# A change to a kernel

A Trainium2 kernel in Tile for eight cores. Each change is traced through the code before it is run; then its result is given, and at the end why.

## The inputs

From the reference program:

~~~python
D_MODEL = 1024
BATCH = 1
SEQ = 1024
DEPTH = 1
MEM_LEN = 256
MIX_WIDTH = D_MODEL
GDN_HEADS = 4
GDN_HEAD_DIM = 128
GDN_WIDTH = GDN_HEADS * GDN_HEAD_DIM
CFM_WIDTH = MIX_WIDTH - GDN_WIDTH
GDN_SHORT_CONV = 4
CHUNK = 64
CFM_KERNEL = 31
XATTN_HEADS = 4
XATTN_HEAD_DIM = D_MODEL // XATTN_HEADS
D_FF = 2816
FFN_CONV = 3
EPS = 1e-6
IN_COLS = 4 * GDN_WIDTH + 2 * GDN_HEADS + 2 * CFM_WIDTH
kernel_name = "hybrid_gdn_conformer_xattn_convffn"
_drawn_inputs = setup_float32
def setup_float32(seed: int = 0) -> dict:
    key = jax.random.key(0)
    ks = jax.random.split(key, 24)
    f32 = jnp.float32
    def nrm(k, shape, scale):
        return jax.random.normal(k, shape, f32) * scale
    x = nrm(ks[0], (BATCH, SEQ, D_MODEL), 1.0)
    mem = nrm(ks[1], (BATCH, MEM_LEN, D_MODEL), 1.0)
    norm_g = 1.0 + nrm(ks[2], (DEPTH, 6, D_MODEL), 0.05)
    w_in = nrm(ks[3], (DEPTH, D_MODEL, IN_COLS), D_MODEL ** -0.5)
    gdn_conv_w = nrm(ks[4], (DEPTH, GDN_SHORT_CONV, 3 * GDN_WIDTH), GDN_SHORT_CONV ** -0.5)
    gdn_a_log = jnp.log(jax.random.uniform(ks[5], (DEPTH, GDN_HEADS), f32, 1.0, 16.0))
    dt = jnp.exp(jax.random.uniform(ks[6], (DEPTH, GDN_HEADS), f32,
                                    math.log(1e-3), math.log(1e-1)))
    gdn_dt_bias = dt + jnp.log(-jnp.expm1(-dt))
    gdn_norm_g = 1.0 + nrm(ks[7], (DEPTH, GDN_HEAD_DIM), 0.05)
    cfm_dw_w = nrm(ks[8], (DEPTH, CFM_KERNEL, CFM_WIDTH), CFM_KERNEL ** -0.5)
    cfm_dw_b = nrm(ks[9], (DEPTH, CFM_WIDTH), 0.02)
    cfm_ln_g = 1.0 + nrm(ks[10], (DEPTH, CFM_WIDTH), 0.05)
    cfm_ln_b = nrm(ks[11], (DEPTH, CFM_WIDTH), 0.02)
    w_out = nrm(ks[12], (DEPTH, MIX_WIDTH, D_MODEL), MIX_WIDTH ** -0.5)
    mem_norm_g = 1.0 + nrm(ks[13], (DEPTH, D_MODEL), 0.05)
    xa_w_q = nrm(ks[14], (DEPTH, D_MODEL, D_MODEL), D_MODEL ** -0.5)
    xa_w_kv = nrm(ks[15], (DEPTH, D_MODEL, 2 * D_MODEL), D_MODEL ** -0.5)
    xa_w_o = nrm(ks[16], (DEPTH, D_MODEL, D_MODEL), D_MODEL ** -0.5)
    ffn_w_up = nrm(ks[17], (DEPTH, D_MODEL, 2 * D_FF), D_MODEL ** -0.5)
    ffn_conv_w = nrm(ks[18], (DEPTH, FFN_CONV, 2 * D_FF), FFN_CONV ** -0.5)
    ffn_conv_b = nrm(ks[19], (DEPTH, 2 * D_FF), 0.02)
    ffn_w_down = nrm(ks[20], (DEPTH, D_FF, D_MODEL), D_FF ** -0.5)
    return {"x": x, "mem": mem, "norm_g": norm_g, "w_in": w_in, "gdn_conv_w": gdn_conv_w,
            "gdn_a_log": gdn_a_log, "gdn_dt_bias": gdn_dt_bias, "gdn_norm_g": gdn_norm_g,
            "cfm_dw_w": cfm_dw_w, "cfm_dw_b": cfm_dw_b, "cfm_ln_g": cfm_ln_g, "cfm_ln_b": cfm_ln_b,
            "w_out": w_out, "mem_norm_g": mem_norm_g, "xa_w_q": xa_w_q, "xa_w_kv": xa_w_kv,
            "xa_w_o": xa_w_o, "ffn_w_up": ffn_w_up, "ffn_conv_w": ffn_conv_w,
            "ffn_conv_b": ffn_conv_b, "ffn_w_down": ffn_w_down}
def setup_float32(seed=0):
    import zlib
    import numpy as np
    out = dict(_drawn_inputs(seed))
    spreads = {}
    factors = {'cfm_ln_b': 4.841, 'ffn_conv_b': 4.067}
    for name, (base, spread) in spreads.items():
        noise = np.random.default_rng([zlib.crc32(name.encode()), seed]).standard_normal(out[name].shape)
        drawn = base * np.exp(spread * noise) if base else spread * noise
        out[name] = __import__('jax').numpy.asarray(drawn.astype(out[name].dtype))
    for name, factor in factors.items():
        out[name] = (out[name] * factor).astype(out[name].dtype)
    return out
def setup_inputs():
    return {k: jnp.asarray(v).astype(jnp.bfloat16) for k, v in setup_float32(0).items()}
~~~

## The kernel

This version passes the check below.

~~~python
import ml_dtypes
import numpy as np
import concourse.bass as bass
from concourse import mybir
AF = mybir.ActivationFunctionType
ALU = mybir.AluOpType
AX = mybir.AxisListType
BF = mybir.dt.bfloat16
F32 = mybir.dt.float32
G8 = [list(range(8))]
EPS = 1e-6
NEG = -30000.0
def input_shard_spec():
    return {}
def _const_bf():
    i = np.arange(128)
    blocks = [np.eye(128)]
    blocks.append(np.where(i[None, :] >= i[:, None], 0.0, NEG))
    for lv in range(7):
        s = 1 << lv
        same = (i[:, None] // (2 * s)) == (i[None, :] // (2 * s))
        lower = ((i[None, :] // s) % 2 == 1) & ((i[:, None] // s) % 2 == 0)
        m = (same & lower).astype(np.float64)
        blocks.append(-m if lv == 0 else m)
    return np.concatenate(blocks, axis=1).astype(ml_dtypes.bfloat16)
def _const_f32():
    i = np.arange(128)
    return np.concatenate([np.eye(128), (i[:, None] <= i[None, :]) * 1.0], axis=1).astype(np.float32)
def _const_core():
    t = np.zeros((8, 128, 2), np.float32)
    for c in range(8):
        t[c, :, 0] = 1.0 if c >= 4 else 0.0
        t[c, :, 1] = 1.0 if c >= 1 else 0.0
    return t
def kernel(tc, ins, outs):
    nc = tc.nc
    x = ins["x"][0]
    mem = ins["mem"][0]
    ng = ins["norm_g"][0]
    w_in = ins["w_in"][0].rearrange("(k p) c -> p k c", p=128)
    out = outs[0][0]
    pid_s = nc.sync.partition_id()
    hd_s = nc.sync.snap(pid_s % 4)
    hf_s = nc.sync.snap(pid_s // 4)
    pid_v = nc.vector.partition_id()
    hd_v = nc.vector.snap(pid_v % 4)
    hf_v = nc.vector.snap(pid_v // 4)
    prev_v = nc.vector.snap((pid_v + 7) % 8)
    V, S, P, T = nc.vector, nc.scalar, nc.gpsimd, nc.tensor
    D = nc.sync.dma_start
    DA = nc.scalar.dma_start
    import contextlib
    es = contextlib.ExitStack()
    with es:
        cst = es.enter_context(tc.sbuf_pool(name="cst", bufs=1))
        mid = es.enter_context(tc.sbuf_pool(name="mid", bufs=1))
        wp = es.enter_context(tc.sbuf_pool(name="wp", bufs=1))
        pP = es.enter_context(tc.psum_pool(name="pP", bufs=2))
        pC = es.enter_context(tc.psum_pool(name="pC", bufs=2))
        pN = es.enter_context(tc.psum_pool(name="pN", bufs=1))
        pS = es.enter_context(tc.psum_pool(name="pS", bufs=1))
        pF = es.enter_context(tc.psum_pool(name="pF", bufs=2))
        def mkps(pool, tag):
            def f(dt=F32):
                n = (512 if dt == F32 else 1024)
                return pool.tile([128, n], dt, name="ps" + tag, tag=tag)
            return f
        psP, psC, psN, psS, psF = mkps(pP, "P"), mkps(pC, "C"), mkps(pN, "N"), mkps(pS, "S"), mkps(pF, "F")
        s_send = mid.tile([128, 128], BF, name="s_send")
        s_recv = mid.tile([128, 8, 128], BF, name="s_recv")
        o_send = mid.tile([128, 8, 128], BF, name="o_send")
        o_recv = mid.tile([128, 8, 128], BF, name="o_recv")
        kv_send = mid.tile([128, 512], BF, name="kv_send")
        kv_all = mid.tile([128, 8, 512], BF, name="kv_all")
        hl_send = mid.tile([128, 16], BF, name="hl_send")
        hl_recv = mid.tile([128, 8, 16], BF, name="hl_recv")
        cctx = tc.collective(
            replica_groups=G8,
            shared_outs=[s_recv[:], o_recv[:], kv_all[:], hl_recv[:]],
            sems=4,
        )
        cc = cctx.__enter__()
        sem_s, sem_o, sem_kv, sem_hl = cc.sems
        cb = cst.tile([128, 9 * 128], BF, name="cb")
        cf = cst.tile([128, 256], F32, name="cf")
        cm = cst.tile([128, 2], F32, name="cm")
        cbd = nc.inline_tensor(_const_bf(), name="cbd")
        cfd = nc.inline_tensor(_const_f32(), name="cfd")
        cmd = nc.inline_tensor(_const_core(), name="cmd")
        ident = cb[:, 0:128]
        identf = cf[:, 0:128]
        Uf = cf[:, 128:256]
        dgc2 = wp.tile([128, 2, 31, 128], BF, name="dgc2", tag="C")
        w_q = wp.tile([128, 8, 1024], BF, name="w_q", tag="B")
        w_out = wp.tile([128, 8, 1024], BF, name="w_out", tag="A")
        epool = tc.sbuf_pool(name="early", bufs=1)
        ep = epool.__enter__()
        w_cfm = ep.tile([128, 8, 1024], BF, name="w_cfm")
        w_a = ep.tile([128, 8, 512], BF, name="w_a")
        w_ab = ep.tile([128, 8, 8], BF, name="w_ab")
        xt = [ep.tile([128, 1024], BF, name=f"xt{n}", tag="xt", bufs=4) for n in range(4)]
        xh = ep.tile([32, 1024], BF, name="xh")
        rows1 = ep.tile([124, 128], BF, name="rows1")
        rows2 = ep.tile([12, 128], BF, name="rows2")
        rowsg = ep.tile([8, 128], BF, name="rowsg")
        rows2b = ep.tile([37, 128], BF, name="rows2b")
        rows3 = ep.tile([88, 128], BF, name="rows3")
        rows4 = ep.tile([88, 128], BF, name="rows4")
        memt = [ep.tile([128, 1024], BF, name=f"memt{m}", tag="xt", bufs=4) for m in range(2)]
        w_kv = ep.tile([128, 8, 256], BF, name="w_kv")
        dt_b = ep.tile([128, 8], BF, name="dt_b")
        wa_v = w_in[:, :, 0:2048].rearrange("p k (b c) -> p k b c", b=4)
        wa_t = w_a[:].rearrange("p k (b c) -> p k b c", b=4)
        def load_wa(k0, k1, b0, b1):
            for b in range(b0, b1):
                D(out=wa_t[:, k0:k1, b, :], in_=wa_v[:, k0:k1, b, bass.ds(hd_s * 128, 128)])
        warm = cst.tile([128, 1], F32, name="warm")
        V.memset(warm[:], 0.0)
        DA(out=cb[:, 0:128], in_=cbd[:, 0:128])
        S.activation(warm[:], warm[:], AF.Tanh)
        D(out=xt[0][:], in_=x[bass.ds(hf_s * 512, 128), :])
        D(out=cm[:], in_=cmd[bass.ds(pid_s, 1)].rearrange("a p f -> (a p) f"))
        D(out=xh[:], in_=x[bass.ds(hf_s * 480, 32), :])
        DA(out=rowsg[:], in_=ng[0].rearrange("(a p) -> a p", p=128))
        DA(out=w_ab[:], in_=w_in[:, :, 2048:2056])
        for n in range(1, 4):
            D(out=xt[n][:], in_=x[bass.ds(hf_s * 512 + 128 * n, 128), :])
        load_wa(0, 8, 1, 2)
        load_wa(0, 8, 0, 1)
        src = ins["gdn_conv_w"][0].rearrange("t (b c) -> t b c", b=3)
        for t in range(3):
            D(out=rows2[4 * t:4 * t + 4, :], in_=src[:, t, bass.ds(hd_s * 128, 128)])
        load_wa(0, 8, 2, 3)
        D(out=dt_b[:, 0:4], in_=ins["gdn_a_log"][0:1, :].to_broadcast([128, 4]))
        D(out=dt_b[:, 4:8], in_=ins["gdn_dt_bias"][0:1, :].to_broadcast([128, 4]))
        D(out=cf[:], in_=cfd[:, :])
        D(out=cb[:, 128:], in_=cbd[:, 128:])
        D(out=rows1[:], in_=ins["cfm_dw_w"][0].rearrange("t (b p) -> (t b) p", p=128))
        for kk in range(4):
            D(out=w_cfm[:, 2 * kk:2 * kk + 2, :], in_=w_in[:, 2 * kk:2 * kk + 2, 2056:3080])
        load_wa(0, 8, 3, 4)
        D(out=rows2b[0:4, :], in_=ins["cfm_dw_b"][0].rearrange("(a p) -> a p", p=128))
        D(out=rows2b[4:8, :], in_=ins["cfm_ln_g"][0].rearrange("(a p) -> a p", p=128))
        D(out=rows2b[8:12, :], in_=ins["cfm_ln_b"][0].rearrange("(a p) -> a p", p=128))
        D(out=rows2b[12:20, :], in_=ng[2].rearrange("(a p) -> a p", p=128))
        D(out=rows2b[20:28, :], in_=ng[4].rearrange("(a p) -> a p", p=128))
        D(out=rows2b[28:36, :], in_=ins["mem_norm_g"][0].rearrange("(a p) -> a p", p=128))
        D(out=rows2b[36:37, :], in_=ins["gdn_norm_g"][0:1, :])
        for m in range(2):
            D(out=memt[m][:], in_=mem[m * 128:(m + 1) * 128, :])
        wkv = ins["xa_w_kv"][0].rearrange("(k p) c -> p k c", p=128)
        D(out=w_kv[:, :, 0:128], in_=wkv[:, :, bass.ds(pid_s * 128, 128)])
        D(out=w_kv[:, :, 128:256], in_=wkv[:, :, bass.ds(pid_s * 128 + 1024, 128)])
        xres = mid.tile([128, 1024], BF, name="xres")
        g1b = mid.tile([128, 1024], BF, name="g1b")
        g3b = mid.tile([128, 1024], BF, name="g3b")
        g5b = mid.tile([128, 1024], BF, name="g5b")
        fcw = ins["ffn_conv_w"][0].rearrange("t (b p) -> (t b) p", p=128)
        wo_v = ins["w_out"][0].rearrange("(k p) c -> p k c", p=128)
        wq_v = ins["xa_w_q"][0].rearrange("(k p) c -> p k c", p=128)
        wxo_v = ins["xa_w_o"][0].rearrange("(k p) c -> p k c", p=128)
        for kk in (2, 3, 0, 1):
            D(out=w_out[:, 2 * kk:2 * kk + 2, :], in_=wo_v[:, 2 * kk:2 * kk + 2, :])
        D(out=xres[:], in_=x[bass.ds(pid_s * 128, 128), :])
        D(out=g1b[:], in_=ng[1:2, :].to_broadcast([128, 1024]))
        for kk in range(4):
            D(out=w_q[:, 2 * kk:2 * kk + 2, :], in_=wq_v[:, 2 * kk:2 * kk + 2, :])
        D(out=g3b[:], in_=ng[3:4, :].to_broadcast([128, 1024]))
        D(out=g5b[:], in_=ng[5:6, :].to_broadcast([128, 1024]))
        D(out=rows3[:], in_=fcw[0:88, :])
        D(out=rows4[0:44, :], in_=fcw[88:132, :])
        D(out=rows4[44:88, :], in_=ins["ffn_conv_b"][0].rearrange("(a p) -> a p", p=128))
        ones_b = cst.tile([128, 128], BF, name="ones_b")
        P.memset(ones_b[:], 1.0)
        ones_f = cst.tile([128, 128], F32, name="ones_f")
        P.memset(ones_f[:], 1.0)
        mhalf = cst.tile([128, 8], F32, name="mhalf")
        P.memset(mhalf[:], -0.5)
        P.memset(o_send[:], 0.0)
        cnt = [0]
        last_pow = [None]
        def rstd(ss, n, inv, pool, parts=128, eps=EPS):
            cnt[0] += 1
            t = pool.tile([128, n], F32, name=f"rs{cnt[0]}")
            V.tensor_scalar(t[:parts], ss, inv, eps, ALU.mult, ALU.add)
            r = pool.tile([128, n], F32, name=f"rr{cnt[0]}")
            last_pow[0] = P.tensor_tensor(r[:parts], t[:parts], mhalf[:parts, 0:n], ALU.pow)
            return r
        def prstd(ss, pool, parts=128):
            cnt[0] += 1
            r = pool.tile([128, 1], F32, name=f"rp{cnt[0]}")
            V.tensor_scalar_add(r[:parts], ss, EPS)
            r2 = pool.tile([128, 1], F32, name=f"rq{cnt[0]}")
            P.tensor_tensor(r2[:parts], r[:parts], mhalf[:parts, 0:1], ALU.pow)
            return r2
        def to_cols(rows, nrow, name, pool, psn):
            p = psn(BF)
            n = nrow
            T.transpose(p[:, 0:nrow], rows[0:nrow, :], cb[0:nrow, 0:nrow])
            t = pool.tile([128, n], F32, name=name)
            V.tensor_copy(t[:], p[:, 0:nrow])
            return t
        g0 = cst.tile([128, 8], F32, name="g0")
        xT = ep.tile([128, 8, 544], BF, name="xT")
        junk = ep.tile([128, 1024], BF, name="junk")
        ssx = ep.tile([128, 8], F32, name="ssx")
        def diag(dst, col, n, w):
            src_ = col if n is None else col[:, :, None].to_broadcast([128, n, w])
            pat = [[-1, w]] if n is None else [[0, n], [-1, w]]
            return P.affine_select(dst, src_, pattern=pat, compare_op=ALU.is_equal, fill=0.0, base=0, channel_multiplier=1)
        def norm_T(src, parts, col, dst_lo, mask=None, dve_sq=False):
            if dve_sq:
                V.scalar_tensor_tensor(junk[:parts], src, 1.0 / 1024, src, ALU.mult, ALU.mult, accum_out=ssx[:parts, col:col + 1])
            else:
                S.activation(junk[:parts], src, AF.Square, scale=1.0 / 32, accum_out=ssx[:parts, col:col + 1])
            r = prstd(ssx[:parts, col:col + 1], ep, parts)
            if mask is not None:
                P.tensor_tensor(r[:parts], r[:parts], mask, ALU.mult)
            dr = ep.tile([128, 128], BF, name="drx", tag="drx", bufs=2)
            P.affine_select(dr[:parts, :parts], r[:parts, 0:1].to_broadcast([parts, parts]), pattern=[[-1, parts]],
                            compare_op=ALU.is_equal, fill=0.0, base=0, channel_multiplier=1)
            for hv in range(2):
                p = (psP, psC)[hv]()
                pv = p[:].rearrange("p (k t) -> p k t", k=4)
                for k in range(4):
                    T.matmul(pv[:, k, 0:parts], src[:, (4 * hv + k) * 128:(4 * hv + k + 1) * 128], dr[:parts, :parts], start=True, stop=True)
                nd = 4 if hv == 0 else 2
                V.tensor_tensor(xT[:, 4 * hv:4 * hv + nd, dst_lo:dst_lo + parts], pv[:, 0:nd, 0:parts],
                                g0[:, 4 * hv:4 * hv + nd, None].to_broadcast([128, nd, parts]), ALU.mult)
                for k in range(nd, 4):
                    S.activation(xT[:, 4 * hv + k, dst_lo:dst_lo + parts], pv[:, k, 0:parts], AF.Copy, scale=g0[:, 4 * hv + k:4 * hv + k + 1])
        p0 = psS(BF)
        T.transpose(p0[:, 0:8], rowsg[0:8, :], cb[0:8, 0:8])
        V.tensor_copy(g0[:], p0[:, 0:8])
        norm_T(xh[:], 32, 7, 0, mask=cm[0:32, 0:1], dve_sq=True)
        norm_T(xt[0][:], 128, 0, 32)
        norm_T(xt[1][:], 128, 1, 160)
        norm_T(xt[2][:], 128, 2, 288)
        norm_T(xt[3][:], 128, 3, 416)
        pr2 = to_cols(rows2, 12, "pr2", ep, psS)
        V.tensor_scalar_mul(pr2[:], pr2[:], 0.5)
        dgq = ep.tile([128, 12, 128], BF, name="dgq")
        diag(dgq[:], pr2, 12, 128)
        zT = ep.tile([128, 3, 516], BF, name="zT")
        qkvT = ep.tile([128, 3, 4, 128], BF, name="qkvT")
        p = psC()
        for b in range(3):
            for k in range(8):
                T.matmul(p[:, 4 * b:4 * b + 3], w_a[:, k, b * 128:(b + 1) * 128], xT[:, k, 29:32], start=(k == 0), stop=(k == 7))
        V.tensor_copy(zT[:, :, 0:3], p[:, 0:12].rearrange("p (b t) -> p b t", b=3)[:, :, 0:3])
        dww = to_cols(rows1, 124, "dww", ep, psN)
        dwwb = ep.tile([128, 31, 4], BF, name="dwwb")
        V.tensor_scalar_mul(dwwb[:], dww[:].rearrange("p (t b) -> p t b", b=4), 0.5)
        pab = psS()
        pabv = pab[:, 0:32].rearrange("p (n c) -> p n c", n=4)
        for n in range(4):
            for k in range(8):
                T.matmul(pabv[:, n, :], xT[:, k, 32 + 128 * n:160 + 128 * n], w_ab[:, k, :], start=(k == 0), stop=(k == 7))
        zab = ep.tile([128, 4, 8], F32, name="zab")
        V.tensor_copy(zab[:], pabv)
        zz = ep.tile([128, 2, 4], F32, name="zz")
        V.tensor_scalar(zz[:, 0], zab[:, :, bass.ds(hd_v, 1)].rearrange("p n o -> p (n o)"),
                        dt_b[:, bass.ds(hd_v + 4, 1)], None, ALU.add)
        V.tensor_copy(zz[:, 1], zab[:, :, bass.ds(hd_v + 4, 1)].rearrange("p n o -> p (n o)"))
        sc = ep.tile([128, 2, 4], F32, name="sc")
        V.scalar_tensor_tensor(sc[:], zz[:], -1.0, zz[:], ALU.mult, ALU.min)
        ee = ep.tile([128, 2, 4], F32, name="ee")
        S.activation(ee[:], sc[:], AF.Exp)
        na = ep.tile([128, 4], F32, name="na")
        S.activation(na[:], dt_b[:, 0:4], AF.Exp)
        ll = ep.tile([128, 2, 4], F32, name="ll")
        S.activation(ll[:], ee[:], AF.Ln, bias=ones_f[:, 0:1])
        gneg = ep.tile([128, 4], F32, name="gneg")
        lnb = ep.tile([128, 4], F32, name="lnb")
        V.scalar_tensor_tensor(gneg[:], zz[:, 0], 0.0, ll[:, 0], ALU.max, ALU.add)
        V.scalar_tensor_tensor(lnb[:], zz[:, 1], 0.0, ll[:, 1], ALU.min, ALU.subtract)
        V.tensor_scalar(gneg[:], gneg[:], na[:, bass.ds(hd_v, 1)], -1.0, ALU.mult, ALU.mult)
        pgc = psS()
        T.matmul(pgc[:, 0:4], Uf, gneg[:], start=True, stop=True)
        T.matmul(pgc[:, 4:8], ones_f[:], gneg[:], start=True, stop=True)
        gcl = ep.tile([128, 2, 4], F32, name="gcl")
        V.tensor_copy(gcl[:], pgc[:, 0:8].rearrange("p (a n) -> p a n", a=2))
        vx = ep.tile([128, 5, 4], F32, name="vx")
        ngc = ep.tile([128, 4], F32, name="ngc")
        V.tensor_scalar_mul(ngc[:], gcl[:, 0], -1.0)
        V.tensor_add(vx[:, 0], gcl[:, 0], lnb[:])
        V.tensor_sub(vx[:, 1], gcl[:, 1], gcl[:, 0])
        V.tensor_copy(vx[:, 2], lnb[:])
        V.tensor_copy(vx[:, 3], gcl[:, 1])
        V.tensor_scalar_add(vx[:, 4], gcl[:, 0], float(np.log(128.0 ** -0.5)))
        fx = ep.tile([128, 5, 4], F32, name="fx")
        S.activation(fx[:], vx[:], AF.Exp)
        def expmat(rowv, name):
            dg = ep.tile([128, 4, 128], F32, name="dg" + name, tag="dg", bufs=1)
            diag(dg[:], rowv, 4, 128)
            pe = psS()
            pev = pe[:].rearrange("p (n t) -> p n t", n=4)
            T.matmul(pe[:], ident, cb[:, None, 128:256].to_broadcast([128, 4, 128]), start=True, stop=False)
            T.matmul(pe[:], ones_f[:], dg[:].rearrange("p n t -> p (n t)"), start=False, stop=True)
            e = ep.tile([128, 4, 128], BF, name="e" + name)
            for n in range(4):
                S.activation(e[:, n, :], pev[:, n, :], AF.Exp, bias=ngc[:, n:n + 1])
            return e
        e1 = expmat(vx[:, 0], "1")
        def evac(i, dst, srcv):
            (S.copy if i % 2 == 0 else V.tensor_copy)(dst, srcv)
        def proj(n):
            c0 = 32 + 128 * n
            p = psP()
            pv = p[:, 0:384].rearrange("p (b t) -> p b t", b=3)
            for b in (1, 0, 2):
                for k in range(8):
                    T.matmul(pv[:, b, :], w_a[:, k, b * 128:(b + 1) * 128], xT[:, k, c0:c0 + 128], start=(k == 0), stop=(k == 7))
            evac(0, zT[:, :, 3 + 128 * n:131 + 128 * n], pv)
        def conv(n):
            p2 = psC()
            pv2 = p2[:, 0:384].rearrange("p (b t) -> p b t", b=3)
            for b in range(3):
                for t in range(4):
                    T.matmul(pv2[:, b, :], dgq[:, 4 * b + t, :], zT[:, b, 128 * n + t:128 * n + t + 128], start=(t == 0), stop=(t == 3))
            th = ep.tile([128, 3, 128], BF, name="thq", tag="thq", bufs=2)
            S.activation(th[:], pv2, AF.Tanh)
            qk = qkvT[:, 0:2, n, :]
            V.scalar_tensor_tensor(qkvT[:, :, n, :], th[:], 1.0, pv2, ALU.add, ALU.mult)
            sq = ep.tile([128, 2, 128], BF, name="sq", tag="sq", bufs=2)
            V.tensor_mul(sq[:], qk, qk)
            pn = (psN, psS)[n % 2]()
            for b in range(2):
                T.matmul(pn[:, b:b + 1], sq[:, b, :], ones_b[:, 0:1], start=True, stop=True)
            r = rstd(pn[:, 0:2], 2, 1.0, ep)
            dr = ep.tile([128, 2, 128], BF, name="dr", tag="dr", bufs=2)
            last_pow[0] = diag(dr[:], r, 2, 128)
            T.matmul(pn[:, 0:256], ones_b[:], dr[:].rearrange("p b t -> p (b t)"), start=True, stop=True)
            V.tensor_tensor(qk, qk, pn[:, 0:256].rearrange("p (b t) -> p b t", b=2), ALU.mult)
        drm = []
        for m in range(2):
            S.activation(junk[:], memt[m][:], AF.Square, scale=1.0 / 32, accum_out=ssx[:, 4 + m:5 + m])
            r = prstd(ssx[:, 4 + m:5 + m], ep)
            dr = ep.tile([128, 128], BF, name=f"drm{m}")
            diag(dr[:], r[:, 0:1].to_broadcast([128, 128]), None, 128)
            drm.append(dr)
        for n in range(4):
            proj(n)
            conv(n)
        l2_pow = last_pow[0]
        e2 = expmat(vx[:, 4], "2")
        qT, kT, vT = qkvT[:, 0], qkvT[:, 1], qkvT[:, 2]
        KV = ep.tile([128, 4, 256], BF, name="KV")
        kd = ep.tile([128, 4, 128], BF, name="kd")
        qf = ep.tile([128, 4, 128], BF, name="qf")
        AT = ep.tile([128, 4, 128], BF, name="AT")
        wu = ep.tile([128, 4, 256], BF, name="wu")
        def msk(lv):
            return cb[:, None, 256 + lv * 128:384 + lv * 128].to_broadcast([128, 2, 128])
        idb2 = cb[:, None, 0:128].to_broadcast([128, 2, 128])
        BT = [[None] * 7, [None] * 7]
        Nm, Mm = [None, None], [None, None]
        def v2(p):
            return p[:, 0:256].rearrange("p (n t) -> p n t", n=2)
        def l_part(hh):
            sl = slice(2 * hh, 2 * hh + 2)
            pk = (psP, psC)[hh]()
            for n in range(2):
                T.matmul(pk[:, n * 128:(n + 1) * 128], kT[:, 2 * hh + n, :], kT[:, 2 * hh + n, :], start=True, stop=True)
            LT = ep.tile([128, 2, 128], BF, name=f"LT{hh}")
            V.tensor_tensor(LT[:], v2(pk), e1[:, sl, :], ALU.mult)
            nm = ep.tile([128, 2, 128], BF, name="Nm", tag=f"Nm{hh}", bufs=2)
            V.tensor_tensor(nm[:], LT[:], msk(0), ALU.mult)
            V.tensor_tensor(nm[:], nm[:], idb2, ALU.add)
            for lv in range(1, 7):
                BT[hh][lv] = ep.tile([128, 2, 128], BF, name=f"BT{hh}{lv}", tag=f"BT{hh}", bufs=5)
                V.tensor_tensor(BT[hh][lv][:], LT[:], msk(lv), ALU.mult)
            pm = (psP, psC)[hh](BF)
            mm = ep.tile([128, 2, 128], BF, name="Mm", tag=f"Mm{hh}", bufs=2)
            for n in range(2):
                T.transpose(pm[:, n * 128:(n + 1) * 128], nm[:, n, :], ident)
            S.copy(mm[:], pm[:, 0:256].rearrange("p (n t) -> p n t", n=2))
            Nm[hh], Mm[hh] = nm, mm
        dgc = []
        for b in range(4):
            dgb = ep.tile([128, 31, 128], BF, name=f"dgc{b}") if b < 2 else dgc2[:, b - 2]
            with tc.issue_after(l2_pow.ins):
                for t0, t1 in ((0, 8), (8, 16), (16, 24), (24, 31)):
                    P.affine_select(dgb[:, t0:t1, :], dwwb[:, t0:t1, b:b + 1].to_broadcast([128, t1 - t0, 128]),
                                    pattern=[[0, t1 - t0], [-1, 128]], compare_op=ALU.is_equal, fill=0.0, base=0, channel_multiplier=1)
            dgc.append(dgb)
        l_part(0)
        l_part(1)
        pr = to_cols(rows2b, 37, "pr", cst, psS)
        dwb, lng, lnbi = pr[:, 0:4], pr[:, 4:8], pr[:, 8:12]
        g2, g4, gm, gng = pr[:, 12:20], pr[:, 20:28], pr[:, 28:36], pr[:, 36:37]
        V.tensor_scalar_mul(pr[:, 4:12], pr[:, 4:12], 0.5)
        V.tensor_scalar_mul(pr[:, 36:37], pr[:, 36:37], 0.5)
        for lv in range(1, 7):
            last = lv == 6
            X = [None, None]
            for hh in range(2):
                px = (psP, psC)[hh]()
                for n in range(2):
                    T.matmul(px[:, n * 128:(n + 1) * 128], BT[hh][lv][:, n, :], Mm[hh][:, n, :], start=True, stop=True)
                X[hh] = ep.tile([128, 2, 128], BF, name="X", tag=f"X{hh}", bufs=2)
                S.mul(X[hh][:], v2(px), -1.0)
            for hh in range(2):
                pn = (psP, psC)[hh]()
                if not last:
                    for n in range(2):
                        T.matmul(pn[:, 256 + n * 128:384 + n * 128], Nm[hh][:, n, :], X[hh][:, n, :], start=True, stop=False)
                        T.matmul(pn[:, 256 + n * 128:384 + n * 128], ident, Mm[hh][:, n, :], start=False, stop=True)
                for n in range(2):
                    T.matmul(pn[:, n * 128:(n + 1) * 128], X[hh][:, n, :], Nm[hh][:, n, :], start=True, stop=True)
                N2 = ep.tile([128, 2, 128], BF, name="Nm", tag=f"Nm{hh}", bufs=2)
                if not last:
                    M2 = ep.tile([128, 2, 128], BF, name="Mm", tag=f"Mm{hh}", bufs=2)
                    mv = pn[:, 256:512].rearrange("p (n t) -> p n t", n=2)
                    evac(hh, M2[:], mv)
                    Mm[hh] = M2
                V.tensor_tensor(N2[:], Nm[hh][:], v2(pn), ALU.add)
                Nm[hh] = N2
        def fb(i):
            return fx[:, i, :, None].to_broadcast([128, 4, 128])
        def tok(src):
            p = psN(BF)
            for n in range(4):
                T.transpose(p[:, n * 128:(n + 1) * 128], src[:, n, :], ident)
            return p[:, 0:512].rearrange("p (n t) -> p n t", n=4)
        pkt = tok(kT)
        V.tensor_tensor(KV[:, :, 0:128], pkt, fb(0), ALU.mult)
        V.tensor_tensor(kd[:], pkt, fb(1), ALU.mult)
        V.tensor_tensor(KV[:, :, 128:256], tok(vT), fb(2), ALU.mult)
        V.tensor_tensor(qf[:], tok(qT), fb(4), ALU.mult)
        for hh in range(2):
            pq = psN()
            for n in range(2):
                T.matmul(pq[:, n * 128:(n + 1) * 128], kT[:, 2 * hh + n, :], qT[:, 2 * hh + n, :], start=True, stop=True)
            V.tensor_tensor(AT[:, 2 * hh:2 * hh + 2, :], v2(pq), e2[:, 2 * hh:2 * hh + 2, :], ALU.mult)
        PT = ep.tile([128, 4, 128], BF, name="PT")
        for hh in range(2):
            pw = (psP, psC)[hh]()
            pwv = pw[:].rearrange("p (n t) -> p n t", n=2)
            for n in range(2):
                T.matmul(pwv[:, n, :], Nm[hh][:, n, :], KV[:, 2 * hh + n, :], start=True, stop=True)
            S.mul(wu[:, 2 * hh:2 * hh + 2, 0:128], pwv[:, :, 0:128], -1.0)
            V.tensor_copy(wu[:, 2 * hh:2 * hh + 2, 128:256], pwv[:, :, 128:256])
            pp = psN()
            ppv = v2(pp)
            for n in range(2 * hh, 2 * hh + 2):
                T.matmul(ppv[:, n - 2 * hh, :], wu[:, n, 0:128], kd[:, n, :], start=True, stop=True)
                V.scalar_tensor_tensor(PT[:, n, :], ident, fx[:, 3, n:n + 1], ppv[:, n - 2 * hh, :], ALU.mult, ALU.add)
        SG = [None] * 5
        for n in range(4):
            pc = psS()
            T.matmul(pc[:, 0:128], kd[:, n, :], wu[:, n, 128:256], start=True, stop=(n == 0))
            if n > 0:
                T.matmul(pc[:, 0:128], PT[:, n, :], SG[n][:, 0:128], start=False, stop=True)
            if n < 3:
                SG[n + 1] = ep.tile([128, 256], BF, name=f"SG{n + 1}")
                V.tensor_copy(SG[n + 1][:, 0:128], pc[:, 0:128])
                T.matmul(pc[:, 128:256], PT[:, n, :], SG[n][:, 128:256] if n > 0 else ident, start=True, stop=True)
                S.copy(SG[n + 1][:, 128:256], pc[:, 128:256])
            else:
                V.tensor_copy(s_send[:], pc[:, 0:128])
        inc = cc.remote_dma_broadcast_einops(s_recv[:], s_send[:], remote_sem=sem_s, repeat="R p f -> S p R f")
        cc.wait_inc(sem_s, inc, acquire=[s_recv[:]], expected_ns=2000)
        pqt = psP()
        pqtv = pqt[:].rearrange("p (n t) -> p n t", n=4)
        for n in range(4):
            T.matmul(pqtv[:, n, :], qf[:, n, :], ident, start=True, stop=False)
            T.matmul(pqtv[:, n, :], wu[:, n, 0:128], AT[:, n, :], start=False, stop=True)
        QT = ep.tile([128, 4, 128], BF, name="QT")
        S.copy(QT[:], pqtv)
        pqg = psP()
        pqgv = pqg[:].rearrange("p (n t) -> p n t", n=4)
        for n in range(1, 4):
            T.matmul(pqgv[:, n, :], SG[n][:, 128:256], QT[:, n, :], start=True, stop=True)
        QG = ep.tile([128, 4, 128], BF, name="QG")
        S.copy(QG[:, 1:4, :], pqgv[:, 1:4, :])
        zg = ep.tile([128, 4, 128], BF, name="zg")
        for n in range(4):
            pgt = psF()
            for k in range(8):
                T.matmul(pgt[:, 0:128], xT[:, k, 32 + 128 * n:160 + 128 * n], w_a[:, k, 384:512], start=(k == 0), stop=(k == 7))
            tg = ep.tile([128, 128], BF, name="tg", tag="tg", bufs=4)
            S.activation(tg[:], pgt[:, 0:128], AF.Tanh, scale=0.5)
            zr = ep.tile([128, 128], BF, name="zr", tag="zr", bufs=4)
            S.copy(zr[:], pgt[:, 0:128])
            V.scalar_tensor_tensor(zg[:, n, :], tg[:], 1.0, zr[:], ALU.add, ALU.mult)
        s_in = ep.tile([128, 128], BF, name="s_in")
        s_in_i = V.tensor_scalar_mul(s_in[:], s_recv[:, bass.ds(hd_v, 1), :].rearrange("p o f -> p (o f)"), cm[:, 0:1])
        po = psP()
        pov = po[:].rearrange("p (n t) -> p n t", n=4)
        for n in range(4):
            T.matmul(pov[:, n, :], AT[:, n, :], wu[:, n, 128:256], start=True, stop=False)
            if n > 0:
                T.matmul(pov[:, n, :], QT[:, n, :], SG[n][:, 0:128], start=False, stop=False)
            po_i = T.matmul(pov[:, n, :], (QT if n == 0 else QG)[:, n, :], s_in[:], start=False, stop=True)
        sso = ep.tile([128, 4], F32, name="sso")
        og = ep.tile([128, 4, 128], BF, name="og")
        jko = ep.tile([128, 128], BF, name="jko")
        for n in range(4):
            S.activation(jko[:], pov[:, n, :], AF.Square, accum_out=sso[:, n:n + 1])
        V.tensor_tensor(og[:], pov, zg[:], ALU.mult)
        ro = rstd(sso[:], 4, 1.0 / 128, ep)
        V.tensor_tensor(o_send[:, bass.ds(hf_v * 4, 4), :], og[:], ro[:, :, None].to_broadcast([128, 4, 128]), ALU.mult)
        inc = cc.remote_dma_broadcast_einops(o_recv[:], o_send[:], remote_sem=sem_o, rearrange="R p S f -> S p R f")
        cc.wait_inc(sem_o, inc, acquire=[o_recv[:]], expected_ns=2000)
        xl = ep.tile([128, 8, 160], BF, name="xl", tag="dgq")
        V.tensor_copy(xl[:], xT[:, :, bass.ds(hd_v * 128, 160)])
        cg = ep.tile([128, 4, 160], BF, name="cg")
        for b in range(4):
            pa = psF()
            for half in (1, 0):
                col = half * 512 + b * 128
                for k in range(8):
                    T.matmul(pa[:, half * 160:half * 160 + 160], w_cfm[:, k, col:col + 128], xl[:, k, :], start=(k == 0), stop=(k == 7))
            th = ep.tile([128, 160], BF, name="th", tag="th", bufs=2)
            S.activation(th[:], pa[:, 160:320], AF.Tanh, scale=0.5)
            ca = ep.tile([128, 160], BF, name="ca", tag="ca", bufs=2)
            S.copy(ca[:], pa[:, 0:160])
            V.scalar_tensor_tensor(cg[:, b, :], th[:], 1.0, ca[:], ALU.add, ALU.mult)
        cv = ep.tile([128, 4, 128], BF, name="cv", tag="e1")
        for b in range(4):
            pcv = psF()
            with tc.issue_after(po_i.ins) if b >= 2 else contextlib.nullcontext():
                for t in range(31):
                    T.matmul(pcv[:, 0:128], dgc[b][:, t, :], cg[:, b, 2 + t:130 + t], start=(t == 0), stop=(t == 30))
            S.activation(cv[:, b, :], pcv[:, 0:128], AF.Identity, bias=dwb[:, b:b + 1])
        with tc.issue_after(s_in_i.ins):
            pmu = psF()
            for b in range(4):
                T.matmul(pmu[:, 0:128], ones_b[:], cv[:, b, :], start=(b == 0), stop=(b == 3))
            xc = ep.tile([128, 4, 128], F32, name="xc", tag="dg", bufs=1)
            V.scalar_tensor_tensor(xc[:], pmu[:, None, 0:128].to_broadcast([128, 4, 128]), -1.0 / 512, cv[:], ALU.mult, ALU.add)
            xs = ep.tile([128, 4, 128], BF, name="xs", tag="e2")
            S.activation(xs[:], xc[:], AF.Square)
            pvr = psF()
            for b in range(4):
                T.matmul(pvr[:, 128:129], xs[:, b, :], ones_b[:, 0:1], start=(b == 0), stop=(b == 3))
            rl = rstd(pvr[:, 128:129], 1, 1.0 / 512, ep)
            dl = ep.tile([128, 128], F32, name="dl")
            V.tensor_scalar_mul(dl[:], identf, rl[:, 0:1])
            T.matmul(pvr[:, 0:128], ones_f[:], dl[:], start=True, stop=True)
            V.tensor_tensor(xc[:], xc[:], pvr[:, None, 0:128].to_broadcast([128, 4, 128]), ALU.mult)
            cT = mid.tile([128, 4, 128], BF, name="cT")
            vc = ep.tile([128, 4, 128], BF, name="vc")
            tcf = ep.tile([128, 4, 128], BF, name="tcf")
            for b in range(4):
                V.tensor_scalar(vc[:, b, :], xc[:, b, :], lng[:, b:b + 1], lnbi[:, b:b + 1], ALU.mult, ALU.add)
            for b in range(4):
                S.activation(tcf[:, b, :], xc[:, b, :], AF.Tanh, scale=lng[:, b:b + 1], bias=lnbi[:, b:b + 1])
            V.scalar_tensor_tensor(cT[:], tcf[:], 1.0, vc[:], ALU.add, ALU.mult)
        ssr = cst.tile([128, 1], F32, name="ssr")
        S.activation(junk[:], xres[:], AF.Square, scale=1.0 / 32, accum_out=ssr[:, 0:1])
        V.tensor_scalar_add(ssr[:], ssr[:], EPS)
        mT = ep.tile([128, 8, 256], BF, name="mT", tag="zT")
        for m in range(2):
            dr = drm[m]
            for hv in range(2):
                p = psF()
                pv = p[:].rearrange("p (k t) -> p k t", k=4)
                for k in range(4):
                    T.matmul(pv[:, k, :], memt[m][:, (4 * hv + k) * 128:(4 * hv + k + 1) * 128], dr[:], start=True, stop=True)
                if hv == 0:
                    V.tensor_tensor(mT[:, 0:4, m * 128:(m + 1) * 128], pv, gm[:, 0:4, None].to_broadcast([128, 4, 128]), ALU.mult)
                else:
                    for k in range(4):
                        S.activation(mT[:, 4 + k, m * 128:(m + 1) * 128], pv[:, k, :], AF.Copy, scale=gm[:, 4 + k:5 + k])
        pkk = psF()
        for k in range(8):
            T.matmul(pkk[:, 0:256], w_kv[:, k, 0:128], mT[:, k, :], start=(k == 0), stop=(k == 7))
        for m in range(2):
            for k in range(8):
                T.matmul(pkk[:, 256 + m * 128:384 + m * 128], mT[:, k, m * 128:(m + 1) * 128], w_kv[:, k, 128:256], start=(k == 0), stop=(k == 7))
        S.copy(kv_send[:], pkk[:])
        inc = cc.remote_dma_broadcast_einops(kv_all[:], kv_send[:], remote_sem=sem_kv, repeat="R p f -> S p R f")
        cc.wait_inc(sem_kv, inc, acquire=[kv_all[:]])
        f3 = to_cols(rows3, 88, "f3", cst, psS)
        f4 = to_cols(rows4, 88, "f4", cst, psS)
        por = psN(BF)
        porv = por[:, 0:512].rearrange("p (n t) -> p n t", n=4)
        orv = ep.tile([128, 4, 128], BF, name="orv")
        V.tensor_copy(orv[:], o_recv[:, bass.ds(hf_v * 4, 4), :])
        for n in range(4):
            T.transpose(porv[:, n, :], orv[:, n, :], ident)
        oT = mid.tile([128, 4, 128], BF, name="oT")
        V.tensor_scalar_mul(oT[:], porv, gng[:, 0:1])
        y = [psC(), psC()]
        for j in range(2):
            for b in range(4):
                T.matmul(y[j][:], oT[:, b, :], w_out[:, b, j * 512:(j + 1) * 512], start=(b == 0), stop=False)
        for j in range(2):
            for b in range(4):
                T.matmul(y[j][:], cT[:, b, :], w_out[:, 4 + b, j * 512:(j + 1) * 512], start=False, stop=(b == 3))
        w_o = wp.tile([128, 8, 1024], BF, name="w_o", tag="C")
        for kk in range(4):
            D(out=w_o[:, 2 * kk:2 * kk + 2, :], in_=wxo_v[:, 2 * kk:2 * kk + 2, :])
        epool.__exit__(None, None, None)
        lpool = es.enter_context(tc.sbuf_pool(name="late", bufs=1, reuse_waits="tile"))
        wup_v = ins["ffn_w_up"][0].rearrange("(k p) c -> p k c", p=128)
        wdn_v = ins["ffn_w_down"][0].rearrange("(k p) c -> p k c", p=128)
        w_up_t = [lpool.tile([128, 8, 2, 256], BF, name=f"wu{i}") for i in range(8)]
        w_down_t = [lpool.tile([128, 2, 1024], BF, name=f"wd{i}") for i in range(9)]
        mp = es.enter_context(tc.sbuf_pool(name="mp", bufs=1))
        def load_ffn(i):
            for j in range(2):
                D(out=w_up_t[i][:, :, j, :], in_=wup_v[:, :, j * 2816 + i * 256:j * 2816 + (i + 1) * 256])
            D(out=w_down_t[i][:] if i < 9 else w_down_t[i], in_=wdn_v[:, 2 * i:2 * i + 2, :])
        def gate(i, src_):
            for sl in (w_up_t[i][:, 0, 0, 0:1], w_up_t[i][:, 0, 1, 0:1], w_down_t[i][:, 0, 0:1]):
                P.tensor_copy(sl, src_)
        for i in range(4):
            gate(i, oT[:, 0, 0:1])
            load_ffn(i)
        jk2 = mid.tile([128, 512], BF, name="jk2")
        jk3 = mid.tile([128, 512], BF, name="jk3")
        def gain_part(yb, gb, hin=None):
            cnt[0] += 1
            c0 = mp.tile([128, 2], F32, name=f"c0{cnt[0]}")
            cs = mp.tile([128, 2, 2], F32, name=f"cs{cnt[0]}")
            yg = []
            for j in range(2):
                sl = slice(j * 512, (j + 1) * 512)
                t = mp.tile([128, 512], F32, name="pt", tag="pt", bufs=2)
                S.activation(jk2[:], yb[j][:], AF.Square, scale=1.0 / 32, accum_out=c0[:, j:j + 1])
                V.tensor_tensor(t[:], yb[j][:], gb[:, sl], ALU.mult)
                if hin is not None:
                    S.activation(jk2[:], t[:], AF.Square, scale=1.0 / 32, accum_out=cs[:, j, 0:1])
                    V.scalar_tensor_tensor(jk3[:], t[:], 2.0 / 1024, hin[:, sl], ALU.mult, ALU.mult, accum_out=cs[:, j, 1:2])
                yg.append(t)
            t = mp.tile([128, 1], F32, name=f"ct{cnt[0]}")
            V.tensor_scalar(t[:], c0[:, 0:1], c0[:, 1:2], EPS, ALU.add, ALU.add)
            r = mp.tile([128, 1], F32, name=f"cr{cnt[0]}")
            P.tensor_tensor(r[:], t[:], mhalf[:, 0:1], ALU.pow)
            return yg, r, cs
        def resid(yb, gb, hin, ssin, gcol, hout, dstT):
            yg, r, cs = gain_part(yb, gb, hin)
            n_ = cnt[0]
            cc2 = mp.tile([128, 2], F32, name=f"cq{n_}")
            V.tensor_add(cc2[:], cs[:, 0], cs[:, 1])
            v_ = mp.tile([128, 1], F32, name=f"cv{n_}")
            V.scalar_tensor_tensor(v_[:], cc2[:, 0:1], r[:, 0:1], cc2[:, 1:2], ALU.mult, ALU.add)
            so = mp.tile([128, 1], F32, name=f"so{n_}")
            V.scalar_tensor_tensor(so[:], v_[:], r[:, 0:1], ssin, ALU.mult, ALU.add)
            r2 = mp.tile([128, 1], F32, name=f"c2{n_}")
            P.tensor_tensor(r2[:], so[:], mhalf[:, 0:1], ALU.pow)
            d2 = mp.tile([128, 128], BF, name=f"d2{n_}")
            diag(d2[:], r2[:, 0:1].to_broadcast([128, 128]), None, 128)
            for j in range(2):
                sl = slice(j * 512, (j + 1) * 512)
                V.scalar_tensor_tensor(hout[:, sl], yg[j][:], r[:, 0:1], hin[:, sl], ALU.mult, ALU.add)
            for j in range(2):
                p = psF()
                pv = p[:].rearrange("p (k t) -> p k t", k=4)
                for k in range(4):
                    T.matmul(pv[:, k, :], hout[:, j * 512 + k * 128:j * 512 + (k + 1) * 128], d2[:], start=True, stop=True)
                ka = 0 if j == 0 else 2
                V.tensor_tensor(dstT[:, 4 * j + ka:4 * j + 4, :], pv[:, ka:4, :], gcol[:, 4 * j + ka:4 * j + 4, None].to_broadcast([128, 4 - ka, 128]), ALU.mult)
                for k in range(ka):
                    S.activation(dstT[:, 4 * j + k, :], pv[:, k, :], AF.Copy, scale=gcol[:, 4 * j + k:4 * j + k + 1])
            return so
        hT = mp.tile([128, 8, 128], BF, name="hT")
        h1 = mp.tile([128, 1024], BF, name="h1", tag="h1", bufs=1)
        h2 = mp.tile([128, 1024], BF, name="h2")
        so1 = resid(y, g1b, xres, ssr[:, 0:1], g2, h1, hT[:])
        for i in range(4, 7):
            gate(i, hT[:, 0, 0:1])
            load_ffn(i)
        qhT = mp.tile([128, 8, 128], BF, name="qhT")
        oaT = mp.tile([128, 8, 128], BF, name="oaT")
        mx = mp.tile([128, 4], F32, name="mx")
        sm = mp.tile([128, 4], F32, name="sm")
        pnn = []
        for g in range(2):
            p = psP()
            pv = p[:].rearrange("p (c t) -> p c t", c=4)
            for c in range(4):
                for k in range(8):
                    T.matmul(pv[:, c, :], w_q[:, k, (4 * g + c) * 128:(4 * g + c + 1) * 128], hT[:, k, :], start=(k == 0), stop=(k == 7))
            S.copy(qhT[:, 4 * g:4 * g + 2, :], pv[:, 0:2, :])
            V.tensor_copy(qhT[:, 4 * g + 2:4 * g + 4, :], pv[:, 2:4, :])
            psc = psF()
            scv = psc[:].rearrange("p (h m) -> p h m", h=2)
            for h2_ in range(2):
                for c in range(2):
                    T.matmul(scv[:, h2_, :], qhT[:, 4 * g + 2 * h2_ + c, :], kv_all[:, 4 * g + 2 * h2_ + c, 0:256], start=(c == 0), stop=(c == 1))
            gs = slice(2 * g, 2 * g + 2)
            V.reduce_max(mx[:, gs], scv, AX.X)
            V.tensor_scalar_mul(mx[:, gs], mx[:, gs], -1.0 / 16)
            pe_ = mp.tile([128, 2, 256], BF, name=f"pe{g}")
            for h2_ in range(2):
                hh = 2 * g + h2_
                S.activation(pe_[:, h2_, :], scv[:, h2_, :], AF.Exp, bias=mx[:, hh:hh + 1], scale=1.0 / 16, accum_out=sm[:, hh:hh + 1])
            V.reciprocal(sm[:, gs], sm[:, gs])
            pnn.append(pe_)
        for g in range(2):
            pt = (psN, psS)[g](BF)
            pn_ = mp.tile([128, 2, 256], BF, name=f"pn{g}")
            for h2_ in range(2):
                V.tensor_scalar_mul(pn_[:, h2_, :], pnn[g][:, h2_, :], sm[:, 2 * g + h2_:2 * g + h2_ + 1])
                for m in range(2):
                    T.transpose(pt[:, (2 * h2_ + m) * 128:(2 * h2_ + m + 1) * 128], pn_[:, h2_, m * 128:(m + 1) * 128], ident)
            pT = mp.tile([128, 4, 128], BF, name=f"pT{g}")
            evac(g + 1, pT[:], pt[:, 0:512].rearrange("p (m t) -> p m t", m=4))
            pov2 = psP()
            for h2_ in range(2):
                for c in range(2):
                    for m in range(2):
                        T.matmul(pov2[:, (2 * h2_ + c) * 128:(2 * h2_ + c + 1) * 128],
                                 kv_all[:, 4 * g + 2 * h2_ + c, 256 + m * 128:384 + m * 128], pT[:, 2 * h2_ + m, :], start=(m == 0), stop=(m == 1))
            pov2v = pov2[:].rearrange("p (c t) -> p c t", c=4)
            S.copy(oaT[:, 4 * g:4 * g + 2, :], pov2v[:, 0:2, :])
            V.tensor_copy(oaT[:, 4 * g + 2:4 * g + 4, :], pov2v[:, 2:4, :])
        wA = wp.tile([128, 8, 2, 512], BF, name="wA", tag="A")
        wB = wp.tile([128, 8192], BF, name="wB", tag="B")
        w_up_t += [wA[:, :, :, 0:256], wA[:, :, :, 256:512],
                   wB[:, 0:4096].rearrange("p (k j c) -> p k j c", k=8, j=2)]
        w_down_t += [wB[:, 4096:6144].rearrange("p (a c) -> p a c", a=2),
                     wB[:, 6144:8192].rearrange("p (a c) -> p a c", a=2)]
        y = [psC(), psC()]
        for j in range(2):
            for k in range(8):
                T.matmul(y[j][:], oaT[:, k, :], w_o[:, k, j * 512:(j + 1) * 512], start=(k == 0), stop=(k == 7))
        fT = mp.tile([128, 8, 130], BF, name="fT")
        resid(y, g3b, h1, so1[:, 0:1], g4, h2, fT[:, :, 2:130])
        V.tensor_copy(hl_send[:].rearrange("p (k t) -> p k t", t=2), fT[:, :, 128:130])
        inc = cc.remote_dma_broadcast_einops(hl_recv[:], hl_send[:], remote_sem=sem_hl, repeat="R p f -> S p R f")
        cc.wait_inc(sem_hl, inc, acquire=[hl_recv[:]], expected_ns=2000)
        V.tensor_scalar_mul(fT[:, :, 0:2], hl_recv[:, bass.ds(prev_v, 1), :].rearrange("p o (k t) -> p (o k) t", t=2), cm[:, 1:2])
        for i in range(7, 11):
            gate(i, fT[:, 0, 0:1])
            load_ffn(i)
        yf = [psC(), psC()]
        def fcol(t, blk):
            idx = t * 44 + blk
            return f3[:, idx:idx + 1] if idx < 88 else f4[:, idx - 88:idx - 87]
        for i in range(22):
            wt = w_up_t[i // 2]
            cs = (i % 2) * 128
            p = (psP, psF, psS, psP, psF)[i % 5]()
            pv = p[:, 0:260].rearrange("p (j t) -> p j t", j=2)
            for j in range(2):
                for k in range(8):
                    T.matmul(pv[:, j, :], wt[:, k, j, cs:cs + 128], fT[:, k, :], start=(k == 0), stop=(k == 7))
            u = []
            for j in range(2):
                blk = i + 22 * j
                t0 = mp.tile([128, 128], F32, name=f"t0{j}", tag=f"t0{j}", bufs=2)
                S.activation(t0[:], pv[:, j, 2:130], AF.Identity, scale=fcol(2, blk), bias=f4[:, 44 + blk:45 + blk])
                V.scalar_tensor_tensor(t0[:], pv[:, j, 1:129], fcol(1, blk), t0[:], ALU.mult, ALU.add)
                V.scalar_tensor_tensor(t0[:], pv[:, j, 0:128], fcol(0, blk), t0[:], ALU.mult, ALU.add)
                u.append(t0)
            sa = mp.tile([128, 128], F32, name="sa", tag="sa", bufs=2)
            S.activation(sa[:], u[0][:], AF.Silu)
            gt = mp.tile([128, 128], BF, name="gt", tag="gt", bufs=3)
            P.tensor_tensor(gt[:], sa[:], u[1][:], ALU.mult)
            for j in range(2):
                T.matmul(yf[j][:], gt[:], w_down_t[i // 2][:, i % 2, j * 512:(j + 1) * 512], start=(i == 0), stop=(i == 21))
        ob = mp.tile([128, 1024], BF, name="ob", tag="h1", bufs=1)
        yg, r5, _ = gain_part(yf, g5b)
        for j in range(2):
            sl = slice(j * 512, (j + 1) * 512)
            V.scalar_tensor_tensor(ob[:, sl], yg[j][:], r5[:, 0:1], h2[:, sl], ALU.mult, ALU.add)
        cctx.__exit__(None, None, None)
        fin = wp.tile([128, 8, 1024], BF, name="fin", tag="C")
        with tc.collective(replica_groups=G8, shared_outs=[fin[:]], sems=1) as c2:
            inc = c2.remote_dma_broadcast_einops(fin[:], ob[:], remote_sem=c2.sems[0], repeat="R p f -> S p R f")
            c2.wait_inc(c2.sems[0], inc, acquire=[fin[:]])
        D(out=out.rearrange("(r p) c -> p r c", p=128), in_=fin[:])
~~~

## The check

Each version is built for the chip and then run in the instruction-level simulator with its race detector on. The run must end, and the outputs must be finite and agree with the reference within bounds. A version can fail by a data race, a semaphore race, a deadlock, NaN or inf, wrong values, a read of memory that it has not written, or a refusal by the build. The simulator fills memory that was never written with NaN and refuses most reads of bytes that still belong to an earlier tile. Tile gives a tile its slot at its first write; tiles of one tag take their slots in the order in which the code first writes them, while other ready work may be reordered; a deadlock over slots is found when the kernel is built.

## Change 1, to the kernel above

~~~diff
--- before.py
+++ after.py
@@ -2,6 +2,7 @@
 import numpy as np
 import concourse.bass as bass
 from concourse import mybir
+from concourse.libnrt import PhysicalAddress, get_dma_mask_from_physical, logical_to_physical_core_id
 AF = mybir.ActivationFunctionType
 ALU = mybir.AluOpType
 AX = mybir.AxisListType
@@ -151,7 +152,7 @@
         wkv = ins["xa_w_kv"][0].rearrange("(k p) c -> p k c", p=128)
         D(out=w_kv[:, :, 0:128], in_=wkv[:, :, bass.ds(pid_s * 128, 128)])
         D(out=w_kv[:, :, 128:256], in_=wkv[:, :, bass.ds(pid_s * 128 + 1024, 128)])
-        xres = mid.tile([128, 1024], BF, name="xres")
+        xres = mid.tile([128, 1024], BF, name="xres", tag="xres")
         g1b = mid.tile([128, 1024], BF, name="g1b")
         g3b = mid.tile([128, 1024], BF, name="g3b")
         g5b = mid.tile([128, 1024], BF, name="g5b")
@@ -659,7 +660,7 @@
             return so
         hT = mp.tile([128, 8, 128], BF, name="hT")
         h1 = mp.tile([128, 1024], BF, name="h1", tag="h1", bufs=1)
-        h2 = mp.tile([128, 1024], BF, name="h2")
+        h2 = mid.tile([128, 1024], BF, name="h2", tag="xres")
         so1 = resid(y, g1b, xres, ssr[:, 0:1], g2, h1, hT[:])
         for i in range(4, 7):
             gate(i, hT[:, 0, 0:1])
@@ -728,6 +729,10 @@
         for i in range(7, 11):
             gate(i, fT[:, 0, 0:1])
             load_ffn(i)
+        cctx.__exit__(None, None, None)
+        fin = wp.tile([128, 8, 1024], BF, name="fin", tag="C")
+        c2ctx = tc.collective(replica_groups=G8, shared_outs=[fin[:]], sems=2)
+        c2 = c2ctx.__enter__()
         yf = [psC(), psC()]
         def fcol(t, blk):
             idx = t * 44 + blk
@@ -743,14 +748,14 @@
             u = []
             for j in range(2):
                 blk = i + 22 * j
-                t0 = mp.tile([128, 128], F32, name=f"t0{j}", tag=f"t0{j}", bufs=2)
+                t0 = mp.tile([128, 128], F32, name=f"t0{j}", tag=f"t0{j}", bufs=3)
                 S.activation(t0[:], pv[:, j, 2:130], AF.Identity, scale=fcol(2, blk), bias=f4[:, 44 + blk:45 + blk])
                 V.scalar_tensor_tensor(t0[:], pv[:, j, 1:129], fcol(1, blk), t0[:], ALU.mult, ALU.add)
                 V.scalar_tensor_tensor(t0[:], pv[:, j, 0:128], fcol(0, blk), t0[:], ALU.mult, ALU.add)
                 u.append(t0)
             sa = mp.tile([128, 128], F32, name="sa", tag="sa", bufs=2)
             S.activation(sa[:], u[0][:], AF.Silu)
-            gt = mp.tile([128, 128], BF, name="gt", tag="gt", bufs=3)
+            gt = mp.tile([128, 128], BF, name="gt", tag="gt", bufs=4)
             P.tensor_tensor(gt[:], sa[:], u[1][:], ALU.mult)
             for j in range(2):
                 T.matmul(yf[j][:], gt[:], w_down_t[i // 2][:, i % 2, j * 512:(j + 1) * 512], start=(i == 0), stop=(i == 21))
@@ -759,9 +764,23 @@
         for j in range(2):
             sl = slice(j * 512, (j + 1) * 512)
             V.scalar_tensor_tensor(ob[:, sl], yg[j][:], r5[:, 0:1], h2[:, sl], ALU.mult, ALU.add)
-        cctx.__exit__(None, None, None)
-        fin = wp.tile([128, 8, 1024], BF, name="fin", tag="C")
-        with tc.collective(replica_groups=G8, shared_outs=[fin[:]], sems=1) as c2:
-            inc = c2.remote_dma_broadcast_einops(fin[:], ob[:], remote_sem=c2.sems[0], repeat="R p f -> S p R f")
-            c2.wait_inc(c2.sems[0], inc, acquire=[fin[:]])
-        D(out=out.rearrange("(r p) c -> p r c", p=128), in_=fin[:])
+        for arm in tc.SwitchCoreId([mybir.EngineType.Pool]):
+            r = arm.logical % 8
+            me = logical_to_physical_core_id(arm.logical, arm.node_id_4, trn_type="TRN2")
+            root = logical_to_physical_core_id(arm.logical - r, arm.node_id_4, trn_type="TRN2")
+            pa = PhysicalAddress.from_phys(root, node_id=arm.node_id_4)
+            for j in range(2):
+                sl = slice(j * 512, (j + 1) * 512)
+                c2.remote_dma(fin[:, r, sl], ob[:, sl], remote_sem=c2.sems[j], pid=pa.pnc, routing_id=pa.rid,
+                              dma_engine_mask=get_dma_mask_from_physical(me, root))
+            for j in range(2):
+                if r == 0:
+                    tot = 0
+                    for q in range(8):
+                        pq = logical_to_physical_core_id(arm.logical + q, arm.node_id_4, trn_type="TRN2")
+                        tot += bin(get_dma_mask_from_physical(pq, root)).count("1")
+                    c2.wait_inc(c2.sems[j], tot, acquire=[fin[:, :, j * 512:(j + 1) * 512]])
+        for j in range(2):
+            sl = slice(j * 512, (j + 1) * 512)
+            D(out=out.rearrange("(r p) c -> p r c", p=128)[:, :, sl], in_=fin[:, :, sl])
+        c2ctx.__exit__(None, None, None)
~~~

### Trace

1. The diff, in order.
 - An import adds `PhysicalAddress`, `get_dma_mask_from_physical` and `logical_to_physical_core_id`.
 - `xres` gets the explicit tag "xres" in `mid`.
 - `h2` moves from `mp` to `mid` under tag "xres", so it shares one slot with `xres`.
 - `cctx.__exit__` moves ahead of the FFN loop. `fin` (`wp`, tag "C") and a second collective with two semaphores are also opened there.
 - `t0{j}` goes from 2 to 3 buffers and `gt` from 3 to 4.
 - The ending changes. The broadcast of `ob` to all cores, waited for on all cores, becomes per-core arms that each send two halves of `ob` to one root. The wait is taken only for `r == 0`. The output DMA is split in two halves and stays outside the arms.

2. `xres` and `h2`. Both are [128, 1024] BF, 2048 bytes per partition, so the slot size fits. `xres` is written by `D(out=xres[:], ...)`. It is read by the `ssr` Square and, in the first `resid`, by the accumulating multiply in `gain_part` and by `V.scalar_tensor_tensor(hout[:, sl], yg[j][:], r[:, 0:1], hin[:, sl], ...)`, where `hin` is `xres` and `hout` is `h1`. Could `h2` need the slot while `xres` is still to be read? `h2` is first written in the second `resid`, where `hin` is `h1`. That call depends on `h1` and on the attention output, both of which come after the first `resid`. No read of `xres` follows, so there is neither a cycle nor a stale name.

3. Buffer counts. `t0` is 128 F32, 512 bytes, and one more buffer for each of two tags adds 1024. `gt` adds 256. `h2` leaving `mp` takes away 2048. The net is 768 bytes less, so space is no concern. Over the loop, `t00` and `t01` each get 22 tiles in 3 slots: trips 0, 1, 2 take slots 0, 1, 2, trip 3 waits for trip 0's `P.tensor_tensor`, and trip 21 waits for trip 18's. `gt` trip 4 waits for trip 0's two matmuls. All of these waits point back in time.

4. Closing `cctx` early. Its four semaphores serve `s_recv`, `o_recv`, `kv_all` and `hl_recv`. Their waits are all issued before the new place, and the last is `cc.wait_inc(sem_hl, inc, acquire=[hl_recv[:]], ...)`. The last reader of `hl_recv` is the `V.tensor_scalar_mul(fT[:, :, 0:2], ...)` just above. `kv_all` is last read in the attention loop. No remote transfer of the first collective follows its exit.

5. `fin` in tag "C". The order in that tag is `dgc2`, `w_o`, `fin`. `w_o` is 8 * 1024 * 2 = 16384 bytes per partition and `fin` is the same. `w_o` is last read by `T.matmul(y[j][:], oaT[:, k, :], w_o[...])`, before the second `resid`. The FFN extras `wA` and `wB` carry tags "A" and "B". Could a peer's write land in `w_o` while it is still read? `fin` is given as `shared_outs` to the collective, as it was before. The ready exchange of the collective is not printed, so that order rests on the builder and is not guessed at.

6. PSUM. `yf = [psC(), psC()]` stays after the second `resid`'s `y`, and the loop still rotates P, F, S. No bank changes owner.

7. `ob`, tag "h1". `h1` is last read in the second `resid`, and `ob` is first written at the end. The halves `ob[:, 0:512]` and `ob[:, 512:1024]` are written by V for j = 0 and 1 and then sent, so each send has its source written. Both operands are SBUF.

8. Destinations. For core 0, `r` = 0 and `root` is core 0; it writes `fin[:, 0, :]` there. For core 3, `r` = 3, `root` is from `arm.logical - 3`, i.e. core 0, and it writes `fin[:, 3, :]` on core 0. For core 7 the slot is 7. All eight slots and both halves are filled on core 0, and disjointly: per partition, slot r half j covers elements r * 1024 + j * 512 up to 512 more. Overlap on the root is excluded.

9. Semaphore count on the root. `tot` sums the mask population count of core q to the root for q = 0..7, while each sender passes the mask of itself to the root. The pairs agree for the eight senders, and each half has its own semaphore. Is the increment of one transfer the number of engines in its mask? The body of `remote_dma` is not printed and the Trainium skill does not say for this call. The count is consistent with one increment per engine, so no fault follows from printed lines.

10. The reads on the root. `D(out=...[:, :, sl], in_=fin[:, :, sl])` reads half j after `wait_inc(c2.sems[j], tot, acquire=[fin[:, :, half]])`. The acquired bytes equal the bytes read, and the split of the output also covers all 1024 columns.

11. The reads elsewhere. Who writes `fin` on core 3? The removed call used `repeat="R p f -> S p R f"` to every core, with a wait on every core. In the new code every arm's `pa` names the root, so no transfer names core 3. Its own arm writes `fin[:, 3, sl]` at the root's address space, not locally. `if r == 0:` also skips the wait there. Yet the closing loop of `D(out=out..., in_=fin[:, :, sl])` stands outside `for arm in tc.SwitchCoreId(...)` and outside any condition, so cores 1 to 7 issue it too.

12. Does anything fill these bytes on cores 1 to 7? The search for `fin` finds the tile call, `shared_outs`, the sends, the acquire and the output DMAs. None is a local write. The slot was last filled by `w_o`, and before that by `dgc2`. The DMA therefore reads 16384 bytes per partition that no instruction wrote as `fin` on those cores and that still carry `w_o`. Their outputs would be weights rather than the result. Whether only core 0's output is compared is not printed; if so, and if the simulator treats the shared tile as taken over by `fin`, the reads would do no visible harm.

13. Weighing. Slot sharing, buffer counts, the early exit, destinations and the root's waits all hold. The fault met first, on every schedule, is the output DMA on seven cores reading a `fin` that only the root receives. That is expected to be refused as a read of another tile's bytes, with wrong output on those cores behind it. The doubt is whether the check looks past core 0.

Verdict before the run: it reads memory that it has not written, or goes out of bounds (chance of passing: 40 in 100).

### Result

The version read memory that it had not written, or went out of bounds.

~~~text
concourse.bass_interp.WorkerFailure: Worker process crashed during simulation: 2 (exit code 1), 6 (exit code 1), 7 (exit code 1)
Worker 2 raised RuntimeError: Attempt to read data for sbuf tensor fin_1837 (id: 277) accessed memory that's potentially conflicting with
- w_o_1490 (line 594, id: 219)
(The other workers' errors are in this exception's `raised`, and on stderr.)
~~~

## Trying a fix

Steps 11 and 12 found it. Worker 2 is core 1, not a root: `fin_1837` there is read by the closing `D(...)` while its tag "C" bytes still belong to `w_o_1490`. Workers 6 and 7 likewise. The output DMAs belong in the `r == 0` arm, on Pool, the switch's engine.

~~~diff
--- before.py
+++ after.py
@@ -780,7 +780,6 @@
                         pq = logical_to_physical_core_id(arm.logical + q, arm.node_id_4, trn_type="TRN2")
                         tot += bin(get_dma_mask_from_physical(pq, root)).count("1")
-                    c2.wait_inc(c2.sems[j], tot, acquire=[fin[:, :, j * 512:(j + 1) * 512]])
-        for j in range(2):
-            sl = slice(j * 512, (j + 1) * 512)
-            D(out=out.rearrange("(r p) c -> p r c", p=128)[:, :, sl], in_=fin[:, :, sl])
+                    sl = slice(j * 512, (j + 1) * 512)
+                    c2.wait_inc(c2.sems[j], tot, acquire=[fin[:, :, sl]])
+                    P.dma_start(out=out.rearrange("(r p) c -> p r c", p=128)[:, :, sl], in_=fin[:, :, sl])
         c2ctx.__exit__(None, None, None)
~~~

Only the root reads `fin`, and each half's DMA waits inside its arm for the count of that half, so no core reads bytes of `w_o`. Pool issues its sends before these reads, so the root does not block its own transfer. The risks are a comparison of outputs on cores 1 to 7, which now write none, a count `tot` that the first fault hid, and the DMA from Pool inside an arm. The patch is somewhat more likely to pass than not. Chance of passing: 66 in 100.

The patched version passed the check.

The run confirms that reading `fin` on the root alone passes, and that the check accepts cores 1 to 7 writing no output; the patched version was not run on a chip. The patch cures the fault and keeps the gather to one root. It gives up the output DMAs' place on the sync queue. "Workers 6 and 7 likewise" is an inference from their shared code: the message prints only exit code 1 for them.

## Why change 1 failed

The rule, from the message and the stated check: most reads of bytes that still belong to an earlier tile are refused, and an output DMA's read of `fin` is one of them. In the kernel before the change, `repeat="R p f -> S p R f"` pushed `ob` to all eight cores, so every core's `fin` was filled before its output DMA.

On a chip (not run) no printed rule makes the read itself fail; those cores would store stale `w_o` bytes, so likely only the checker objects.

The trace in hindsight. Steps 11 and 12 decided it. Step 3 is false where it says of `t00` and `t01` that "trip 3 waits for trip 0's `P.tensor_tensor`": that reads only `u[1]`, so it holds for `t01`; `t00` is last read by `S.activation(sa[:], u[0][:], AF.Silu)`. Steps 5 and 9 rested on left-out lines, the collective's ready exchange and the body of `remote_dma`; the patched version passed with both as they were. Step 12's doubt is settled: the simulator does not treat listing in `shared_outs` as taking the slot over on a core that receives nothing. The patched version passed with no output written by cores 1 to 7, so the check does not require the result in their outputs.

To carry over. When a broadcast to all cores becomes a send to one root, check every read of the receive tile that all cores still run: where neither a local write nor a remote one fills it, the bytes still belong to an earlier tile or were never written.
